# A change to a kernel

A Trainium2 kernel in raw Bass. Each change is traced through the code before it is run; then its result is given, and at the end why.

## The inputs

From the reference program:

~~~python
D_MODEL = 1024
BATCH = 1
SEQ = 256
DEPTH = 1
LRU_WIDTH = 512
LRU_BLOCKS = 8
LRU_BD = LRU_WIDTH // LRU_BLOCKS
LRU_C = 8.0
CONV_W = 4
DIFF_HEADS = 4
DIFF_HD = 64
DIFF_QBLK = 128
SWA_HEADS = 8
SWA_KV_HEADS = 2
SWA_GROUP = SWA_HEADS // SWA_KV_HEADS
SWA_HD = 64
WINDOW = 128
SWA_BLK = WINDOW
N_BRANCHES = 3
BRANCH_WIDTH = 512
REL_BUCKETS = 32
REL_MAX_DIST = 128
N_ATTN_HEADS = DIFF_HEADS + SWA_HEADS
N_EXPERTS = 32
TOP_K = 4
D_FF = 1024
SWIGLU_LIMIT = 7.0
SWIGLU_ALPHA = 1.702
MOE_BLK = 128
NORM_EPS = 1e-6
NEG_INF = -1e30
IN_SPLITS = (LRU_WIDTH, LRU_WIDTH,
             DIFF_HEADS * 2 * DIFF_HD, DIFF_HEADS * 2 * DIFF_HD, DIFF_HEADS * 2 * DIFF_HD,
             SWA_HEADS * SWA_HD, SWA_KV_HEADS * SWA_HD, SWA_KV_HEADS * SWA_HD,
             N_BRANCHES * D_MODEL)
IN_WIDTH = sum(IN_SPLITS)
MEM_LEN = 256
SSM_WIDTH = 512
SSM_GROUP = 16
SSM_GROUPS = SSM_WIDTH // SSM_GROUP
SSM_STATE = 64
DSA_HEADS = 8
DSA_HEAD_DIM = 64
IDX_HEADS = 4
IDX_DIM = 64
def setup_inputs(seed=0):
    out = dict(first_inputs(seed))
    for name, value in second_inputs(seed + 1).items():
        if name != "x":
            out[name + "_2"] = value
    return out
def setup_inputs(seed=0):
    import zlib
    import numpy as np
    out = dict(_drawn_inputs(seed))
    spreads = {}
    factors = {'norm_mix': 3.009,
     'lru_ba': 8.0,
     'lru_bx': 8.0,
     'diff_qnorm': 3.5,
     'diff_knorm': 8.0,
     'diff_subln': 3.221,
     'swa_qnorm': 6.079,
     'swa_knorm': 4.982,
     'swa_sinks': 5.72,
     'b1': 4.225,
     'b2': 5.015,
     'g_mem_2': 8.0,
     'lam_re_2': 200.0,
     'c_re_2': 175.616,
     'g_q_2': 30.292,
     'g_k_2': 28.281,
     'g_qm_2': 8.0,
     'g_km_2': 8.0,
     'b_expert_2': 34.092,
     'lam_im_2': 64.0,
     'log_dt_2': 64.0,
     'b_re_2': 64.0,
     'b_im_2': 64.0,
     'c_im_2': 64.0,
     'w_glu_2': 4.536,
     'g_ffn_2': 6.79,
     'b_group_2': 8.0}
    for name, (base, spread) in spreads.items():
        noise = np.random.default_rng([zlib.crc32(name.encode()), seed]).standard_normal(out[name].shape)
        drawn = base * np.exp(spread * noise) if base else spread * noise
        out[name] = jnp.asarray(drawn.astype(out[name].dtype))
    for name, factor in factors.items():
        out[name] = (out[name] * factor).astype(out[name].dtype)
    return out
~~~

## The kernel

This version passes the check below. Parts that the changes do not touch are left out, as marked.

~~~python
import math
from contextlib import ExitStack
import numpy as np
import concourse.bass as bass
from concourse import mybir
ALU = mybir.AluOpType
ACT = mybir.ActivationFunctionType
F32 = mybir.dt.float32
I32 = mybir.dt.int32
AX = mybir.AxisListType.X
NSLOT = 10
RING = 8
# ... lines 13 to 47 left out
    def wait_ge(self, sem, value):
        if self.met.get(id(sem), 0) < value:
            self.e.wait_ge(sem, value)
            self.met[id(sem)] = value
# ... lines 52 to 59 left out
    def mark(self):
        return (self.sem, self.n)
def bc(ap, axis, shape):
    return ap.unsqueeze(axis).to_broadcast(shape)
# ... lines 64 to 74 left out
def build(nc, a, out, ctx):
    sem = lambda name: ctx.enter_context(nc.semaphore(name))
    s_pe, s_act, s_dve, s_pool = (sem(n) for n in ("s_pe", "s_act", "s_dve", "s_pool"))
    s_w = [sem(f"s_w{i}") for i in range(NSLOT)]
    s_x, s_c, s_c2, s_cv, s_vr, s_b, s_gb, s_g, s_wa = (
        sem(n) for n in ("s_x", "s_c", "s_c2", "s_cv", "s_vr", "s_b", "s_gb", "s_g", "s_wa"))
# ... lines 81 to 88 left out
    small = ctx.enter_context(nc.sbuf_tensor("small", [128, 108], F32))
    psum = ctx.enter_context(nc.psum_tensor("ps", [128, 4096], F32))
    banks = [psum[:, 512 * i:512 * i + 512] for i in range(8)]
    gd = nc.dram_tensor("bias_rows", (12, 384), F32).ap()
    pe, act, dve, pool, got, wts, slot, bank = (Marks(0) for _ in range(8))
    read = Marks((s_pe, 0))
    px, py, psp, pr = Marks(0), Marks(0), Marks(0), Marks(0)
    tables = (pe, act, dve, pool, got, wts, slot, bank, read, px, py, psp, pr)
    def A(off, *shape, part=None):
        n = int(np.prod(shape))
        return cut(ar[:, off:off + n] if part is None else ar[part[0]:part[1], off:off + n], shape)
    def RG_(i, off, *shape):
        n = int(np.prod(shape))
        if i >= RING:
            return A(MORE[i - RING] + off, *shape)
        return cut(ring[:, i * SLOT + off:i * SLOT + off + n], shape)
    def ps(*name):
        return banks[bank[name if len(name) > 1 else name[0]]]
# ... lines 107 to 109 left out
    X, XN, HT, Y, GMo, GFo, KMTo, VMo, CST, VCo, COL = (
        10832, 12880, 14928, 16976, 19024, 20048, 21072, 22096, 23120, 23760, 23888)
    MORE = (GMo, 6736)
    XV, XNV, YV = A(X, 2, 1024), A(XN, 2, 1024), A(Y, 2, 1024)
    HV = A(HT, 8, 256)
    GM, GF = A(GMo, 1024), A(GFo, 1024)
    KMT, VM = A(KMTo, 4, 256), A(VMo, 2, 512)
    ident, j8, ones, iota, upper = (A(CST + 128 * i, 128) for i in range(5))
    VC = A(VCo, 128)
# ... lines 119 to 126 left out
    b_router, sinks, nsink, mod = cols(32), cols(8), cols(8), cols(2, 16)
    A1, A2, cc, sp, spt, halfb = cols(8), cols(8), cols(8), cols(4), cols(4), cols(8)
    lam, g8, ssx, rx = cols(4), cols(1), cols(2), cols(2)
    ssm_, rm = cols(2), cols(2)
    POS = cols(2)
    cg = cols(16)
    craw, gmem = cg[:, 0:8], cg[:, 8:16]
    st_ = [small[:, 16 * i:16 * i + 16] for i in range(2)]
    nrm = small[:, 32:92]
# ... lines 136 to 138 left out
    vecs = [("b_ada0", r8(a["b_ada"][0, 0:2048]), 16),
# ... lines 140 to 143 left out
            ("lam", r8(a["lru_lambda"][0]), 4), ("g_mix", r8(a["g_mix_2"][0]), 8),
            ("g_ffn", r8(a["g_ffn_2"][0]), 8),
            ("d_skip", r8(a["d_skip_2"][0]), 4), ("subln", r8(a["diff_subln"][0]), 1),
            ("g_qm", r8(a["g_qm_2"][0]), 1), ("g_km", r8(a["g_km_2"][0]), 1),
# ... lines 148 to 152 left out
    NROW = row_at[0]
    vcol = lambda name, i=0, n=1: VC[:, rows[name] + i:rows[name] + i + n]
    VR = A(0, 128)
    OH, MK, GS, REL = A(128, 384, part=(0, 32)), A(512, 384, part=(0, 12)), A(896, 384, part=(0, 12)), A(
        1280, 12, part=(0, 32))
    LAMV, LJ = A(1296, 4, 64), A(1552, 2, 64)
# ... lines 159 to 165 left out
    B2, CT = A(HT, 1024, part=(32, 64)), A(HT + 1024, 256, part=(32, 64))
    MRG = [A(GMo + 128 * i, 128) for i in range(2)]
    DQ, DK, DV, SQ = (RG_(4, 1024 * i, 2, 512) for i in range(4))
# ... lines 169 to 181 stand in the diff
    HGR, ATB = A(2048, 8, 64), A(2560, 8, 128)
    ACB, YG_ = A(3584, 4, 256), A(4608, 4, 512)
    SB = A(6656, 1024).rearrange("p (e i b s) -> p e i b s", e=4, i=2, b=2)
# ... lines 185 to 208 left out
    LB = [RG_(3, 512 * i, 4, 128) for i in range(2)]
    LC = [RG_(3, 1024 + 512 * i, 4, 128) for i in range(2)]
    BD = [RG_(3, 2048 + 512 * i, 16, 2, 16) for i in range(2)]
    CR, CI = RG_(3, 3072, 4, 128), RG_(3, 3584, 4, 128)
    U, RT, QM = RG_(6, 0, 4, 256), RG_(6, 1024, 2, 896), RG_(6, 2816, 2, 512)
    S5S = ((ring, 3 * SLOT + 2048, 6 * SLOT + 1024), (ar, XN, Y))
    W5 = [[cut(m[:, o:o + 1024], (4, 256)) for o in (o0, o0 + 1024, o1, o1 + 1024)] for m, o0, o1 in S5S]
    YG, SGT = W5[0][2], W5[0][3]
    TC = RG_(6, 3072, 4, 256)
# ... lines 218 to 228 left out
    w_in, w_in2 = kpn(a["w_in"][0]), kpn(a["w_in_2"][0])
    w_ada = kpn(a["w_ada"][0])
# ... lines 231 to 236 stand in the diff
        held, turn, count = [None] * NSLOT, {}, [0] * NSLOT
        def fetch(name, src, *shape, lane):
            k = turn.get(lane, 0)
            turn[lane] = k + 1
            i = lane[k % len(lane)]
            if held[i] is not None:
                q.wait_ge(done, pe[("free",) + held[i]])
                if held[i][0] in ("w1", "w2"):
                    q.wait_ge(s_px, px[("free",) + held[i]])
                    q.wait_ge(s_py, py[("free",) + held[i]])
            q.e.dma_start(RG_(i, 0, *shape), src).then_inc(sems[i], 16)
            count[i] += 16
            held[i] = tag + name
            slot[tag + name], wts[tag + name] = i, count[i]
        def rest(name, src, *shape):
            q.e.dma_start(RG_(held.index(tag + name), SLOT // 2, *shape), src).then_inc(s_rest, 16)
        return fetch, rest
    def sync(q):
        fetch, rest = fetcher(q, s_w, s_pe)
        d1 = (0, 1, 2, 3)
        def ada(p, h):
            fetch(("ada", p, h), w_ada[:, :, 1024 * p + 512 * h:1024 * p + 512 * h + 512], 8, 512, lane=d1)
        def gate(c):
            fetch(("gate", 1, c), w_in[:, :, 3328 + 512 * c:3840 + 512 * c], 8, 512, lane=d1)
# ... lines 261 to 269 stand in the diff
        for name, c0, n in (("xr", 0, 512), ("gr", 512, 512), ("dq", 1024, 512), ("dk", 1536, 512),
                            ("dv", 2048, 512), ("sq", 2560, 512), ("skv", 3072, 256)):
            fetch((name,), w_in[:, :, c0:c0 + n], 8, n, lane=d1)
# ... lines 273 to 281 left out
        ada(4, 1)
        for h in range(2):
            fetch(("wo", 1, h), kpn(a["w_out"][0])[:, :, HALF(h)], 8, 512, lane=d1)
        ada(5, 0)
        ada(5, 1)
        m1 = (7, 4, 5, 6, 0, 1, 2, 3)
        q.wait_ge(s_pe, pe["br", 1, 1, 1])
        q.wait_ge(s_dve, dve["od"])
        for u in range(NE):
            w1, w2 = a["w1"][0, u], a["w2"][0, u]
            for c in range(4):
                fetch(("w1", u, c), w1[256 * c:256 * c + 256, :].rearrange("(p r) n -> p r n", r=2), 2, 2048,
                      lane=m1)
# ... lines 295 to 300 stand in the diff
            fetch((name,), w_in2[:, :, c0:c0 + n], 8, n, lane=d2)
        q.wait_ge(s_dve, dve["x2", 1])
# ... lines 303 to 306 left out
        got["lam"] = 48
        q.e.dma_start(BR, a["b_re_2"][0].rearrange("(j q) p h -> (q p) j h", q=2)).then_inc(s_bb, 16)
        q.e.dma_start(BI, a["b_im_2"][0].rearrange("(j q) p h -> (q p) j h", q=2)).then_inc(s_bb, 16)
        fetch(("u",), w_in2[:, :, 0:512], 8, 512, lane=d2)
# ... lines 311 to 319 left out
        got["bc"] = k
        def up(n, h, lane):
            w = (a["w_up_ssm_2"], a["w_up_dsa_2"], a["w_up_mem_2"])[n][0]
            fetch(("up", n, h), kpn(w)[:, :, HALF(h)], 4, 512, lane=lane)
        def out2(h, lane):
            fetch(("wo", 2, h), kpn(a["w_out_2"][0])[:, :, HALF(h)], 8, 512, lane=lane)
        for c in range(6):
            fetch(("gate", 2, c), w_in2[:, :, 1988 + 512 * c:2500 + 512 * c], 8, 512, lane=d2)
# ... lines 328 to 361 left out
        for h, tb in ((0, 0), (0, 1), (1, 0), (1, 1)):
            q.wait_ge(s_dve, dve["sum", 2, NE // 4 - 1, 0, tb, h])
            q.e.dma_start(out[0, 128 * tb:128 * tb + 128, HALF(h)], XV[:, tb, HALF(h)]).then_inc(s_out, 16)
        q.wait_ge(s_out, 64)
    class Tensor:
        def __init__(self, t, sems, tag=()):
            self.t, self.sems, self.tag, self.held, self.turn = t, sems, tag, {}, {}
        def claim(self, *name, lane=ALL):
            name = name if len(name) > 1 else name[0]
            k = self.turn.get(lane, 0)
            self.turn[lane] = k + 1
            i = lane[k % len(lane)]
            if i in self.held:
                self.t.wait_ge(*read[self.held[i]])
            self.held[i] = name
            bank[name] = i
            return banks[i]
        def weights(self, *name):
            name = self.tag + name
            self.t.wait_ge(self.sems[slot[name]], wts[name])
            return slot[name]
        def free(self, *name):
            pe[("free",) + self.tag + name] = self.t.n
        def sums(self, o, pairs):
            for i, (l, r) in enumerate(pairs):
                ins = self.t.e.matmul(o, l, r, start=(i == 0), stop=(i == len(pairs) - 1))
            return self.t(ins)
# ... lines 389 to 402 left out
    def tensor_ada(t, w, p, h, lane=ALL):
        W = RG_(w.weights("ada", p, h), 0, 8, 512)
# ... lines 405 to 411 left out
        w.free("ada", p, h)
    def tensor_ada_out(t, w, p, h, lane=ALL):
        b = w.claim("mod", p, h, lane=lane)
        t.wait_ge(s_dve, dve["mr", p, h])
        if p in (2, 5):
            for j in range(4):
                ins = t.e.matmul(b[:, TB(j)], ident[:, 32 * j:32 * j + 1].to_broadcast([128, 128]),
                                 (MR if p == 2 else MRG)[h], start=True, stop=True)
            pe["mod", p, h] = t(ins)
        else:
            pe["mod", p, h] = t(t.e.transpose(b[:, 0:128], MR[h], ident))
    def tensor_start(t, w):
        e = t.e
        t.wait_ge(s_c, 16)
# ... lines 426 to 455 stand in the diff
        for k in ks:
            b = w.claim(name, k)
            for tb in range(2):
                ins = t.e.transpose(b[:, TB(tb)], (XNV if src is None else src)[:, tb, TB(k)], ident)
            pe[name, k] = t(ins)
    def tensor_turned(t, w, name, tb, src):
        t.wait_ge(s_dve, dve["scaled", name, tb])
        for g in range(2):
            b = w.claim(name, tb, g)
            for i in range(4):
                ins = t.e.transpose(b[:, TB(i)], src[:, tb, TB(4 * g + i)], ident)
            pe[name, tb, g] = t(ins)
    def proj_f(t, w, name):
        W = RG_(w.weights(name), 0, 8, 512)
        for f in range(4):
            b = w.claim(name, f)
            pe[name, f] = w.sums(b[:, 0:256], [(W[:, k, TB(f)], HV[:, k, :]) for k in range(8)])
        w.free(name)
    def proj_r(t, w, name, n, after=None):
        W = RG_(w.weights(name), 0, 8, n)
        for tb in range(2):
# ... lines 477 to 479 left out
            pe[name, tb] = w.sums(b[:, 0:n], [(HV[:, k, TB(tb)], W[:, k, :]) for k in range(8)])
        w.free(name)
    def gate_half(t, w, blk, i):
        c, tb, half = i // 4, i // 2 % 2, i % 2
        if half == 0:
            w.claim("gate", blk, c, tb, lane=FILL)
        W = RG_(w.weights("gate", blk, c), 0, 8, 512)
# ... lines 487 to 489 left out
        if half == 1:
            pe["gate", blk, c, tb] = t(ins)
            if tb == 1:
                w.free("gate", blk, c)
    def turned(t, w, name, src, n):
        for c in range(n):
            b = w.claim(name, c, lane=REST)
            for tb in range(2):
                ins = t.e.transpose(b[:, TB(tb)], src[:, tb, TB(c)], ident)
            pe[name, c] = t(ins)
    def turn_p(t, w, blk, u, maps, kc):
        t.wait_ge(s_dve, dve["p", blk, u])
        b = w.claim("pt", blk, u, lane=(6,))
        for n, (i, c) in enumerate([(i, c) for i in maps for c in range(kc)]):
            ins = t.e.transpose(b[:, TB(n)], P[u % 2][:, i, TB(c)], ident)
        pe["pt", blk, u] = t(ins)
    def tensor_dense1(t, w):
        e = t.e
        t.wait_ge(s_dve, dve["xn"])
        tensor_features(t, w, "h1", ks=range(4))
        tensor_ada_out(t, w, 1, 1)
# ... lines 511 to 522 stand in the diff
        t.wait_ge(s_wa, got["wa"])
        for c in range(4):
            t.wait_ge(s_dve, dve["xc", c])
            for i, W in enumerate((WA, WX)):
                b = w.claim("lru", c, i)
                pe["lru", c, i] = w.sums(b[:, 0:256], [(W[:, c, :], XC[:, c, :])])
        proj_r(t, w, "dv", 512)
        proj_r(t, w, "sq", 512)
# ... lines 531 to 596 left out
    def tensor_out(t, w, blk):
# ... lines 598 to 602 left out
        t.wait_ge(s_act, act["mt", blk])
        W = [RG_(w.weights("wo", blk, h), 0, 8, 512) for h in range(2)]
        for tb in range(2):
# ... lines 606 to 614 left out
    TL1, TL2, HL, YL = (4, 5, 6), (3, 4, 5), (0, 1, 2), (6, 7)
# ... lines 616 to 641 left out
    def tensor_route(t, w, m, W, n, cap):
        b = w.claim("rt", m)
        t.wait_ge((s_rt, s_r2)[m - 1], got["rt", m])
# ... lines 645 to 670 left out
    def turned_picks(t, b, u, passes):
        for i, n in enumerate(passes):
            for tb in range(2):
                ins = t.e.transpose(b[:, TB(2 * i + tb)], SWB[:, n, tb, :, :].rearrange("p d s -> p (d s)"), ident)
        return ins
    def gather_pair(t, w, b, p, h, ks):
        e = 2 * p % 4
        for k in ks:
            n = w.sums(b[:, TB(k)], [(XNV[:, tb, TB(4 * h + k)], SB[:, e:e + 2, 0, tb, :]) for tb in range(2)])
        return n
    def gather_weights(t, w, u, lane):
        b = w.claim("swt", 2, u, lane=lane)
        t.wait_ge(s_dve, dve["sel", 2, u])
        for tb in range(2):
            ins = t.e.transpose(b[:, TB(tb)], SWB2[:, 0, tb, :], ident)
        pe["swt", 2, u] = t(ins)
    def gather_rows(t, w, u, lane):
        t.wait_ge(s_dve, dve["pick", 2, u])
        t.wait_ge(s_act, act["rows", 2])
        for h in range(2):
            b = w.claim("hg", 2, u, h, lane=lane)
            for k in range(4):
                pe["hg", 2, u, h, k] = w.sums(b[:, TB(k)], [(XNV[:, tb, TB(4 * h + k)], SB2[u % 2][:, tb, :])
# ... lines 694 to 697 left out
    def spread(t, w, u, lane):
        t.wait_ge(s_act, act["yg", 2, u, 0])
        for tb in range(2):
# ... lines 701 to 706 stand in the diff
        t.wait_ge(s_dve, dve["pick", 1, 1])
        t.wait_ge(s_act, act["rows", 1])
# ... lines 709 to 759 left out
        for u in range(NE):
# ... lines 761 to 876 left out
            px["l2", u] = x.n
            py["l2", u] = y.n
# ... lines 879 to 884 stand in the diff
        for tb in range(2):
            tensor_turned(t, w, "h3", tb, XNV)
        t.wait_ge(s_ssm, got["lam"])
        b = w.claim("lr")
        e.transpose(b[:, 0:16], lr, ident[0:16, 0:16])
        pe["lr"] = t(e.transpose(b[:, 16:32], li, ident[0:16, 0:16]))
        proj_r(t, w, "kqi", 452, "h3")
        proj_r(t, w, "q2", 512)
        def index(tb):
            for pr in range(2):
                for i in range(2):
                    r = slice(64 * i, 64 * i + 64)
                    b = w.claim("ix", tb, pr, i, lane=REST)
                    pe["ix", tb, pr, i] = w.sums(b[:, 0:256], [(QIT[r, pr, TB(tb)], KIT[r, :])])
# ... lines 899 to 913 left out
        for i in range(2):
# ... lines 915 to 920 left out
            t.wait_ge(s_bc, got["bc"])
# ... lines 922 to 1006 left out
        W = RG_(w.weights("glu"), 0, 4, 512)
# ... lines 1008 to 1092 left out
    def sync_past1(q):
        p_pe, p_act, p_dve, p_w = past_sems[0]
        with Region(q, 1, None) as r:
            r.e.dma_start(B1P, a["b1"][0]).then_inc(s_pb, 16)
            fetch, _ = fetcher(r, p_w, p_pe, ("past1",))
# ... lines 1098 to 1102 left out
    def sync_past2(q):
        p_pe, p_act, p_dve, p_w = past_sems[1]
        with Region(q, 2, None) as r:
            fetch, _ = fetcher(r, p_w, p_pe, ("past2",))
# ... lines 1107 to 1246 left out
    def mean_root(v, ss, width, name):
        dve["ms", name] = v(v.own.tensor_scalar(ss, ss, 1.0 / width, 1e-6, ALU.mult, ALU.add))
        v.wait_ge(s_act, act["root", name])
    def scaled_rows(v, dst, src, r):
        for tb in range(2):
            n = v(v.own.tensor_scalar(dst[:, tb, :], src[:, tb, :], r[:, tb:tb + 1], None, ALU.mult))
        return n
    def scaled_block(v, name, tb, dst, src):
        ss, r = ssx[:, tb:tb + 1], rx[:, tb:tb + 1]
        v.wait_ge(s_act, act["sq", name, tb])
# ... lines 1257 to 1273 left out
    def features(v, name, dst, A_, B_):
        for k in range(8):
            v.wait_ge(s_pe, pe[name, k])
            b = ps(name, k)[:, 0:256]
            if B_ is None:
                n = v(v.own.tensor_scalar(dst[:, k, :], b, A_[:, k:k + 1], None, ALU.mult))
            else:
                n = v(v.own.tensor_scalar(dst[:, k, :], b, A_[:, k:k + 1], B_[:, k:k + 1], ALU.mult, ALU.add))
            read[name, k] = v.mark()
        dve[name] = n
    def turned_v(v, name, dst, n, gain, after=None):
        for c in range(n):
            v.wait_ge(s_pe, pe[name, c] if after is None else after)
            k = v(v.own.tensor_scalar(dst[:, c, :], ps(name, c)[:, 0:256], gain, None, ALU.mult))
            read[name, c] = v.mark()
        return k
# ... lines 1290 to 1293 left out
    def vector_ada_out(v, p, h):
        v.wait_ge(s_pe, pe["mod", p, h])
        b = ps("mod", p, h)
        if p in (2, 5):
            v.wait_ge(s_gb, 32)
            g = (GM if p == 2 else GF)[:, HALF(h)]
            v(v.own.tensor_tensor(g, b[:, :], g, ALU.add))
        else:
            c = (p % 3) * 8 + 4 * h
            v(v.own.tensor_tensor(mod[:, p // 3, c:c + 4], b[:, 0:128:32],
                                  vcol("b_ada0" if p < 3 else "b_ada3", c, 4), ALU.add))
        read["mod", p, h] = v.mark()
    def vector_scale(v, A_, nm, p):
        v(v.own.scalar_tensor_tensor(out=A_, in0=mod[:, p, 8:16], scalar=1.0, in1=vcol(nm, 0, 8),
                                     op0=ALU.add, op1=ALU.mult))
    def vector_start(v):
        v.wait_ge(s_pe, pe["cg"])
        dve["cg"] = v(v.own.tensor_copy(cg, ps("cg")[:, 0:16]))
        read["cg"] = v.mark()
        v.wait_ge(s_act, act["c"])
# ... lines 1314 to 1350 stand in the diff
        vector_scale(v, A1, "norm_mix", 0)
    def vector_constants(v):
        v(v.own.tensor_scalar(halfb, vcol("ba", 0, 8), 0.5, None, ALU.mult))
        dve["halfb"] = v.n
        v.wait_ge(s_act, act["spt"])
        v(v.own.tensor_scalar(sp, vcol("lam", 0, 4), -1.0, 0.0, ALU.mult, ALU.max))
        v(v.own.tensor_tensor(sp, sp, spt, ALU.add))
        v(v.own.tensor_scalar(sp, sp, -4.0, None, ALU.mult))
        v(v.own.tensor_tensor(lam[:, 2:3], lam[:, 0:1], lam[:, 1:2], ALU.subtract))
        v(v.own.tensor_scalar(lam[:, 3:4], lam[:, 2:3], -1.0, -LAMBDA_INIT, ALU.mult, ALU.add))
        v(v.own.tensor_scalar(g8, vcol("subln"), 1.0 - LAMBDA_INIT, None, ALU.mult))
    def vector_softmax(v, blk, u, nk, scale, sink):
        st = st_[u % 2]
        v.wait_ge(s_pe, pe["s", blk, u])
        if blk == 1:
            n = u % 4
            bias = (bc(R[:, n, 0:nk][:, ::-1], 1, [128, 2, nk]) if u < 8 else
# ... lines 1368 to 1372 left out
            v(v.own.scalar_tensor_tensor(out=biased, in0=pair(1, u)[:, :, 0:nk], scalar=scale, in1=bias,
# ... lines 1374 to 1376 left out
            v(v.own.tensor_reduce(st[:, 0:2], biased, AX, ALU.max))
            scale = 1.0
        else:
            v(v.own.tensor_reduce(st[:, 0:2], pair(blk, u)[:, :, 0:nk], AX, ALU.max))
        if sink is None:
            dve["nb", blk, u] = v(v.own.tensor_scalar(st[:, 2:4], st[:, 0:2], -scale, None, ALU.mult))
        else:
            v(v.own.scalar_tensor_tensor(out=st[:, 2:4], in0=st[:, 0:2], scalar=-scale, in1=nsink[:, sink:sink + 2],
                                         op0=ALU.mult, op1=ALU.min))
            dve["nb", blk, u] = v(v.own.tensor_tensor(st[:, 8:10], sinks[:, sink:sink + 2], st[:, 2:4], ALU.add))
    def vector_weights(v, blk, u, nk, sink):
# ... lines 1388 to 1391 left out
        v(v.own.reciprocal(st[:, 6:8], st[:, 4:6]))
        for i in range(2):
            n = v(v.own.tensor_scalar(p[:, i, 0:nk], p[:, i, 0:nk], st[:, 6 + i:7 + i], None, ALU.mult))
# ... lines 1395 to 1402 stand in the diff
            v(v.own.tensor_scalar(x, XR[:, c, :], vcol("conv_w", 12 + c), vcol("conv_b", c), ALU.mult, ALU.add))
            for tap in range(3):
                d = 3 - tap
                dve_n = v(v.own.scalar_tensor_tensor(out=x[:, d:256], in0=XR[:, c, 0:256 - d],
                                                     scalar=vcol("conv_w", tap * 4 + c), in1=x[:, d:256],
# ... lines 1408 to 1410 left out
        v(v.own.scalar_tensor_tensor(out=XR, in0=XR, scalar=1.0, in1=bc(sp, 2, [128, 4, 256]),
                                     op0=ALU.add, op1=ALU.mult))
        dve["rg"] = v.n
        v(v.own.scalar_tensor_tensor(out=XC, in0=IG, scalar=1.0, in1=XC, op0=ALU.add, op1=ALU.mult))
        v.wait_ge(s_act, act["aa"])
        v(v.own.tensor_tensor(IG, AA, AA, ALU.mult))
        dve["mult"] = v(v.own.scalar_tensor_tensor(out=XR, in0=IG, scalar=1.0, in1=XR, op0=ALU.add, op1=ALU.mult))
        junk = A(Y, 32, 64)
        v.wait_ge(s_act, act["dk"])
        v(v.own.tensor_tensor(junk, DQK, DQK, ALU.mult))
        v(v.own.tensor_reduce(nrm[:, 0:32], junk, AX, ALU.add))
# ... lines 1422 to 1425 left out
        v(v.own.tensor_reduce(nrm[:, 32:48], junk[:, 0:16, :], AX, ALU.add))
        v(v.own.tensor_tensor(junk[:, 0:4, :], sk3, sk3, ALU.mult))
        v(v.own.tensor_reduce(nrm[:, 48:52], junk[:, 0:4, :], AX, ALU.add))
# ... lines 1429 to 1486 left out
        o3, j3 = (z.rearrange("p b (h w) -> p (b h) w", w=128) for z in (OTK, RG_(5, 2048, 2, 512)))
# ... lines 1488 to 1500 left out
        for tb in range(2):
# ... lines 1502 to 1531 left out
        v(v.own.scalar_tensor_tensor(out=RK, in0=rk, scalar=1.0, in1=SEL[m - 1], op0=ALU.add, op1=ALU.mult))
# ... lines 1533 to 1581 left out
    def vector_spread(v, u):
        order = [(tb, h) for tb in range(2) for h in range(2)]
        if u == NE // 4 - 1:
            order = [(tb, h) for h in range(2) for tb in range(2)]
        for tb, h in order:
            v.wait_ge(s_pe, pe["sp", 2, u, 0, tb, h])
            o = XV[:, tb, HALF(h)]
            dve["sum", 2, u, 0, tb, h] = v(v.own.tensor_tensor(o, ps("sp", 2, u, 0, tb, h)[:, :], o, ALU.add))
            read["sp", 2, u, 0, tb, h] = v.mark()
    def vector_quarters(v, u):
        v.wait_ge(s_pe, pe["sp", 1, u])
        v.wait_ge(s_ps, psp[u])
        for tb in range(2):
            for h in range(2):
                o, b = YV[:, tb, HALF(h)], ps("sp", 1, u, 2 * tb + h)[:, :]
                if u == 0:
                    v(v.own.tensor_copy(o, b))
# ... lines 1599 to 1604 stand in the diff
        v(v.own.memset(E, LOW))
        v.wait_ge(s_pe, pe["rt", 1, 1])
        v.wait_ge(s_b, got["b"])
        b = ps("rt", 1)[:, 0:128].rearrange("p (b n) -> p b n", b=2)[:, :, 0:32]
        v(v.own.tensor_tensor(E[:, :, 0:32], b, bc(b_router, 1, [128, 2, 32]), ALU.add))
        read["rt", 1] = v.mark()
        for tb in range(2):
# ... lines 1612 to 1614 left out
        for tb in range(2):
# ... lines 1616 to 1619 left out
        v(v.own.tensor_reduce(SM, CMB, AX, ALU.add))
        v(v.own.reciprocal(SM, SM))
        dve["cmb", 1] = v(v.own.tensor_tensor(CMB, CMB, bc(SM, 2, [128, 2, 32]), ALU.mult))
# ... lines 1623 to 1636 left out
        for u in range(NE):
# ... lines 1638 to 1644 left out
            for n in range(4):
# ... lines 1646 to 1661 left out
                    v.wait_ge(s_py, py["at", u - 1, 3])
                o = ACB[:, n, :].rearrange("p (r q) -> p q r", r=2)
                dve["ac", u, n] = v(v.own.tensor_tensor(o, lin.rearrange("p (q r) -> p q r", r=2),
# ... lines 1665 to 1670 stand in the diff
        v(v.own.tensor_scalar(k, k, MAGIC, None, ALU.add))
        v(v.own.tensor_scalar(k, k, MAGIC, None, ALU.subtract))
        for cst in (C1, C2, C3):
            v(v.own.scalar_tensor_tensor(out=ang, in0=k, scalar=-cst, in1=ang, op0=ALU.mult, op1=ALU.add))
        return v(v.own.tensor_scalar(ang, ang, 3.1415925, -3.1415925, ALU.min, ALU.max))
    def vector_dense2(v):
        for tb in range(2):
            v(v.own.tensor_tensor(YV[:, tb, :], YV[:, tb, :], GF, ALU.mult))
            dve["x2", tb] = v(v.own.tensor_tensor(XV[:, tb, :], XV[:, tb, :], YV[:, tb, :], ALU.add))
        for tb in range(2):
            scaled_block(v, "h3", tb, XNV, XV)
        for tb in range(2):
            features_block(v, "h3", tb, vcol("g_mix", 0, 8), None)
# ... lines 1684 to 1697 left out
        v.wait_ge(s_pos, got["pos"])
        v(v.own.tensor_copy(PR, PRI.bitcast(I32)))
        own = KD
        v(v.own.tensor_tensor(own, PR.rearrange("p (b q) -> p b q", b=2), bc(ident, 1, [128, 2, 128]), ALU.mult))
        v(v.own.tensor_reduce(POS, own, AX, ALU.add))
        for tb in range(2):
# ... lines 1704 to 1735 left out
        def rotate(h0, n):
            lo, hi = r4[:, :, h0:h0 + n, 0:32], r4[:, :, h0:h0 + n, 32:64]
            w1, w2 = (NJ[:, 896 * i:896 * i + 64 * n].rearrange("p (b h w) -> p b h w", b=2, w=32) for i in range(2))
            cs, sn = (bc(z, 2, [128, 2, n, 32]) for z in (CS, SN))
            v(v.own.tensor_tensor(w1, lo, sn, ALU.mult))
            v(v.own.tensor_tensor(w2, hi, sn, ALU.mult))
            v(v.own.tensor_tensor(lo, lo, cs, ALU.mult))
            v(v.own.tensor_tensor(lo, lo, w2, ALU.subtract))
            v(v.own.tensor_tensor(hi, hi, cs, ALU.mult))
            v(v.own.tensor_tensor(hi, hi, w1, ALU.add))
# ... lines 1746 to 1755 left out
        ss = nrm[:, 16:34]
# ... lines 1757 to 1798 left out
        def turn_in(c):
            m, o0, o1 = S5S[c % 2]
            step = (o1 - o0) // 256
# ... lines 1802 to 1877 left out
        for tb in range(2):
# ... lines 1879 to 1886 left out
    def vector_moe2(v):
# ... lines 1888 to 1891 left out
        v.wait_ge(s_r2, got["rt", 2])
# ... lines 1893 to 1896 left out
        for tb in range(2):
# ... lines 1898 to 1900 left out
        for tb in range(2):
# ... lines 1902 to 1908 left out
        for tb in range(2):
# ... lines 1910 to 1914 left out
        for tb in range(2):
# ... lines 1916 to 1951 left out
    def root(s, ss, name):
        s.wait_ge(s_dve, dve["ms", name])
        act["root", name] = s(s.own.activation(ss, ss, ACT.Sqrt))
    def root_block(s, name, tb, ready, junk):
        s.wait_ge(s_dve, ready)
        act["sq", name, tb] = s(s.own.activation(junk[:, tb, :], XV[:, tb, :], ACT.Square,
                                                 accum_out=ssx[:, tb:tb + 1]))
        root(s, ssx[:, tb:tb + 1], (name, tb))
    def squares(s, name, src, junk, ss):
        for tb in range(2):
            n = s(s.own.activation(junk[:, tb, :], src[:, tb, :], ACT.Square, accum_out=ss[:, tb:tb + 1]))
        act["sq", name] = n
    def scalar_start(s):
        e = s.e
        e.dma_start(CGR[0:8, :], r8(a["c"][0])).then_inc(s_cv, 16)
# ... lines 1967 to 1978 stand in the diff
            for o in range(0, 128, width):
# ... lines 1980 to 1985 stand in the diff
        few = [(REL, a["rel_bias"]), (OH, a["consts"][0:32, 384:768]), (MK, a["consts"][0:12, 768:1152]),
               (b_router, a["b_router"][0:1, :].partition_broadcast(128)),
               (LAMV, a["diff_lambda"][0:1].partition_broadcast(128)),
               (sinks, a["swa_sinks"][0:1, :].partition_broadcast(128))]
        for dst, src in few:
            e.dma_start(dst, src).then_inc(s_b, 16)
        got["b"] = 16 * len(few)
        s.wait_ge(s_pool, pool["wax"])
        k = 0
        for W, nm in ((WA, "lru_wa"), (WX, "lru_wx")):
            for hf in range(2):
                r = slice(64 * hf, 64 * hf + 64)
# ... lines 1998 to 2011 stand in the diff
        s.wait_ge(s_dve, dve["lam"])
        s(s.own.activation(lam[:, 0:2], lam[:, 0:2], ACT.Exp))
        act["spt"] = s(s.own.activation(spt, spt, ACT.Ln, bias=1.0))
        e.dma_start(gd, GS).then_inc(s_g, 16)
# ... lines 2016 to 2018 left out
        got["rt", 1] = 16
# ... lines 2020 to 2022 left out
    def scalar_rows(s, name, dst, n=512):
        for tb in range(2):
            s.wait_ge(s_pe, pe[name, tb])
            k = s(s.own.activation(dst[:, tb, :], ps(name, tb)[:, 0:n], ACT.Copy))
            read[name, tb] = s.mark()
        act[name] = k
    def scalar_gate(s, blk, g):
        c, tb = g // 2, g % 2
        s.wait_ge(s_pe, pe["gate", blk, c, tb])
        n = s(s.own.activation(GATE[c][:, tb, :], ps("gate", blk, c, tb)[:, :], ACT.Tanh, scale=0.5))
# ... lines 2033 to 2035 left out
    def scalar_exps(s, blk, u, nk, scale, sink):
# ... lines 2037 to 2054 left out
    def scalar_mt(s, blk):
        for k in range(8):
            s.wait_ge(s_pe, pe[f"mt{blk}", k])
# ... lines 2058 to 2060 left out
    def scalar_dense1(s):
        for name, dst in (("xr", XR), ("gr", GRT)):
# ... lines 2063 to 2081 left out
        for tb in range(2):
# ... lines 2083 to 2104 left out
        for tb in range(2):
            root_block(s, "h2", tb, dve["x1", tb, 1], YV)
        k = 16
        for dst, src in ((GQ, a["g_q_2"][0:1, :].partition_broadcast(128)),
                         (GK, a["g_k_2"][0:1, :].partition_broadcast(128)), (INV, a["consts"][:, 1408:1440])):
            s.e.dma_start(dst, src).then_inc(s_pos, 16)
# ... lines 2111 to 2143 left out
    def scalar_gather_pair(s, p, h):
# ... lines 2145 to 2148 left out
        act["hg", 1, p, h] = s(s.own.activation(HGB[p % 2][:, 4 * h:4 * h + 4, :],
                                                ps("hg", 1, p, h).rearrange("p (k s) -> p k s", k=4), ACT.Copy))
        read["hg", 1, p, h] = s.mark()
    def scalar_rest(s, u):
# ... lines 2153 to 2156 left out
        act["rest", u] = s(s.own.activation(HGR, ps("hr", u).rearrange("p (k s) -> p k s", k=8), ACT.Copy))
        read["hr", u] = s.mark()
    def scalar_gather_weights(s, u):
# ... lines 2160 to 2162 left out
        s(s.own.activation(SWT2[u % 2][:, 0:1, :], ps("swt", 2, u)[:, 0:256].rearrange("p (i q) -> p i q", i=1),
                           ACT.Copy))
        read["swt", 2, u] = s.mark()
    def scalar_gather(s, u, l1):
        scalar_gather_weights(s, u)
        for h in range(2):
            s.wait_ge(s_pe, pe["hg", 2, u, h, 3])
            if u > 1:
                s.wait_ge(s_pe, l1(u - 2))
            n = s(s.own.activation(HGB[u % 2][:, 4 * h:4 * h + 4, :],
# ... lines 2173 to 2178 stand in the diff
        for tb in range(2):
            n = s(s.own.activation(CMB[:, tb, :], E[:, tb, 0:32], ACT.Exp, bias=NM[:, tb:tb + 1]))
        act["cmb", 1] = n
# ... lines 2182 to 2187 left out
        def sigmoid(u, n):
            glu, _, sg = TM[n % 2]
            s.wait_ge(s_dve, dve["glu", u, n])
            act["sg", u, n] = s(s.own.activation(sg, glu, ACT.Sigmoid, scale=1.702))
        def evict(u, n):
# ... lines 2193 to 2199 left out
            act["yg", 1, u, n] = s(s.own.activation(YG_[:, n, :], ps("l2", u, n)[:, :], ACT.Copy))
            read["l2", u, n] = s.mark()
        for u in range(NE):
# ... lines 2203 to 2220 left out
            evict(u, 1)
            turned_act(s, u, 3, (3,))
# ... lines 2223 to 2228 stand in the diff
            s.wait_ge(s_pe, pe["at", u, k])
        elif k == 2:
# ... lines 2231 to 2237 left out
        for i, n in enumerate(passes):
            o = ATB.rearrange("p (s r) n -> p r s n", s=4)[:, :, :, 32 * n:32 * n + 32]
            m = s(s.own.activation(o, ps("at", u, k)[:, 256 * i:256 * i + 256].rearrange(
                "p (r s n) -> p r s n", r=2, s=4), ACT.Copy))
        read["at", u, k] = s.mark()
        act["at", u, k] = m
    def scalar_dense2(s):
        e = s.e
        for tb in range(2):
# ... lines 2247 to 2259 left out
        for tb in range(2):
# ... lines 2261 to 2268 left out
        def turn(name, dst, n):
            for c in range(n):
                s.wait_ge(s_pe, pe[name, c])
                o = dst if n == 1 else dst[:, c, :]
                k = s(s.own.activation(o, ps(name, c)[:, 0:256], ACT.Copy))
                read[name, c] = s.mark()
            return k
# ... lines 2276 to 2352 left out
        for tb in range(2):
# ... lines 2354 to 2356 left out
        for tb in range(2):
# ... lines 2358 to 2361 left out
        for tb in range(2):
# ... lines 2363 to 2390 left out
    def gpsimd(g):
# ... lines 2392 to 2400 left out
        while n < 256:
# ... lines 2402 to 2408 left out
            step = min(16, 512 // n)
# ... lines 2410 to 2482 left out
~~~

## The check

Each version is built for the chip and then run in the instruction-level simulator with its race detector on. The run must end, and the outputs must be finite and agree with the reference within bounds. A version can fail by a data race, a semaphore race, a deadlock, NaN or inf, wrong values, a read of memory that it has not written, or a refusal by the build. The simulator fills memory that was never written with NaN and refuses most reads of bytes that still belong to an earlier tile.

## Change 1, to the kernel above

~~~diff
--- before.py
+++ after.py
@@ -169,13 +169,15 @@
     DQK = RG_(4, 0, 32, 64)
     SQT, SK2, KT2, OTK = RG_(4, 0, 4, 256), RG_(4, 1024, 2, 256), RG_(4, 1536, 2, 256), RG_(4, 3072, 2, 512)
     XR, XC, IG, AA = (RG_(5, 1024 * i, 4, 256) for i in range(4))
-    KM, KMJ = RG_(5, 2048, 2, 512), RG_(5, 3072, 2, 512)
     R, GRT = RG_(6, 0, 12, 256), RG_(6, 3072, 4, 256)
     QT, KT = A(XN, 4, 256), A(XN + 1024, 4, 256)
     P = [A(Y + 512 * i, 2, 256) for i in range(2)]
     PT = [A(Y + 1024 + 512 * i, 4, 128) for i in range(2)]
     MG, MT = A(Y, 2, 1024), A(XN, 8, 256)
-    MEMT = A(Y, 8, 256)
+    memory_rows = lambda: RG_(slot["mem",], 0, 2, 1024)
+    memory_junk = lambda: RG_(slot["mem",], 2048, 2, 1024)
+    memory_features = lambda: RG_(slot["mem",], 2048, 8, 256)
+    memory_keys = lambda: [RG_(slot["mem",], 1024 * i, 2, 512) for i in range(2)]
     OTMP = [A(2048 + 512 * i, 512) for i in range(2)]
     XS = A(0, 2, 1024)
     HGB = [A(1024 * i, 8, 128) for i in range(2)]
@@ -231,6 +233,7 @@
     wkv = kpn(a["w_mem_kv_2"][0])
     LATE = {1: (2, 1), 5: (3, 0), 9: (3, 1)}
     LATE_BIAS = 14
+    MEMORY = 21
     HALF = lambda h: slice(512 * h, 512 * h + 512)
     TB = lambda tb: slice(128 * tb, 128 * tb + 128)
     def fetcher(q, sems, done, tag=()):
@@ -261,9 +264,6 @@
         def branch(n):
             for h in range(2):
                 fetch(("br", n, h), kpn(a["w_branch"][0, n])[:, :, HALF(h)], 4, 512, lane=d1)
-        fetch(("mem",), a["mem_2"][0].rearrange("(b p) d -> p b d", p=128), 2, 1024, lane=d1)
-        for h in range(2):
-            fetch(("kv", h), wkv[:, :, HALF(h)], 8, 512, lane=d1)
         for p in range(2):
             for h in range(2):
                 ada(p, h)
@@ -295,6 +295,11 @@
             for g in range(2):
                 fetch(("w2", u, g), w2[512 * g:512 * g + 512, :].rearrange("(s p r) n -> p s r n", s=2, r=2),
                       2, 2, 1024, lane=m1)
+            if u == MEMORY:
+                fetch(("mem",), a["mem_2"][0].rearrange("(b p) d -> p b d", p=128), 2, 1024, lane=m1)
+            if u in (MEMORY + 2, MEMORY + 3):
+                h = u - MEMORY - 2
+                fetch(("kv", h), wkv[:, :, HALF(h)], 8, 512, lane=m1)
         sync_past1(q)
         d2 = (0, 1, 2)
         for name, c0, n in (("kqi", 1024, 452), ("q2", 512, 512), ("qm", 1476, 512)):
@@ -426,30 +431,17 @@
         t.wait_ge(s_cv, 32)
         b = w.claim("cg")
         pe["cg"] = t(e.transpose(b[:, 0:16], CGR, ident[0:16, 0:16]))
-        MX = RG_(w.weights("mem"), 0, 2, 1024)
-        t.wait_ge(s_dve, dve["mn"])
-        for k in range(8):
-            b = w.claim("mt", k)
-            for tb in range(2):
-                ins = e.transpose(b[:, TB(tb)], MX[:, tb, TB(k)], ident)
-            pe["mt", k] = t(ins)
-        w.free("mem")
-        t.wait_ge(s_dve, dve["mt"])
-        for h in range(2):
-            W = RG_(w.weights("kv", h), 0, 8, 512)
-            for tb in range(2):
-                b = w.claim("kv", h, tb)
-                pe["kv", h, tb] = w.sums(b[:, :], [(MEMT[:, k, TB(tb)], W[:, k, :]) for k in range(8)])
-            w.free("kv", h)
-        t.wait_ge(s_vr, got["vr"])
-        b = w.claim("vc")
-        pe["vc"] = t(e.transpose(b[:, 0:NROW], VR[0:NROW, :], ident[0:NROW, 0:NROW]))
-        t.wait_ge(s_b, got["b"])
-        b = w.claim("gs")
-        pe["gs"] = w.sums(b[0:12, 0:384], [(REL, OH)])
         chunks = [(p, h) for p in range(2) for h in range(2)]
         for n, (p, h) in enumerate(chunks):
             tensor_ada(t, w, p, h)
+            if n == 0:
+                t.wait_ge(s_vr, got["vr"])
+                b = w.claim("vc")
+                pe["vc"] = t(e.transpose(b[:, 0:NROW], VR[0:NROW, :], ident[0:NROW, 0:NROW]))
+            if n == 1:
+                t.wait_ge(s_b, got["b"])
+                b = w.claim("gs")
+                pe["gs"] = w.sums(b[0:12, 0:384], [(REL, OH)])
             if n:
                 tensor_ada_out(t, w, *chunks[n - 1])
     def tensor_features(t, w, name, src=None, ks=range(8)):
@@ -511,12 +503,6 @@
         tensor_features(t, w, "h1", ks=range(4, 8))
         t.wait_ge(s_dve, dve["h1"])
         proj_f(t, w, "xr")
-        t.wait_ge(s_dve, dve["km"])
-        for c in range(4):
-            b = w.claim("kmt", c)
-            for tb in range(2):
-                ins = e.transpose(b[:, TB(tb)], KM[:, tb, TB(c)], ident)
-            pe["kmt", c] = t(ins)
         proj_f(t, w, "gr")
         proj_r(t, w, "dq", 512)
         proj_r(t, w, "dk", 512)
@@ -701,6 +687,30 @@
             for h in range(2):
                 b = w.claim("sp", 2, u, 0, tb, h, lane=lane)
                 pe["sp", 2, u, 0, tb, h] = w.sums(b[:, :], [(SWT2[u % 2][:, 0, TB(tb)], YG2[:, HALF(h)])])
+    def tensor_memory(t, w, step):
+        if step == 1:
+            t.wait_ge(s_dve, dve["mn"])
+            for k in range(8):
+                b = w.claim("mt", k, lane=TL1)
+                for tb in range(2):
+                    ins = t.e.transpose(b[:, TB(tb)], memory_rows()[:, tb, TB(k)], ident)
+                pe["mt", k] = t(ins)
+        if step in (2, 3):
+            h = step - 2
+            t.wait_ge(s_dve, dve["mt"])
+            W = RG_(w.weights("kv", h), 0, 8, 512)
+            for tb in range(2):
+                b = w.claim("kv", h, tb, lane=TL1)
+                pe["kv", h, tb] = w.sums(b[:, :], [(memory_features()[:, k, TB(tb)], W[:, k, :]) for k in range(8)])
+            w.free("kv", h)
+        if step == 4:
+            t.wait_ge(s_dve, dve["km"])
+            for c in range(4):
+                b = w.claim("kmt", c, lane=TL1)
+                for tb in range(2):
+                    ins = t.e.transpose(b[:, TB(tb)], memory_keys()[0][:, tb, TB(c)], ident)
+                pe["kmt", c] = t(ins)
+            w.free("mem")
     def tensor_moe1(t, w):
         e = t.e
         tensor_route(t, w, 1, WR1, 32, 128)
@@ -879,6 +889,7 @@
             for g in range(2):
                 w.free("w2", u, g)
                 px["free", "w2", u, g], py["free", "w2", u, g] = x.n, y.n
+            tensor_memory(t, w, u - MEMORY)
         spread1(NE - 1, counts[NE - 1])
     def tensor_dense2(t, w):
         e = t.e
@@ -1314,37 +1325,17 @@
         v(v.own.scalar_tensor_tensor(out=cc, in0=cc, scalar=1.0, in1=craw, op0=ALU.add, op1=ALU.mult))
         v(v.own.tensor_scalar(cc, cc, 0.5, None, ALU.mult))
         dve["cb"] = v(v.own.tensor_copy(CB, bc(cc, 2, [128, 8, 32])))
-        MX = RG_(slot["mem",], 0, 2, 1024)
-        v.wait_ge(s_act, act["sq", "mem"])
-        mean_root(v, ssm_, 1024.0, "mem")
-        v(v.own.reciprocal(rm, ssm_))
-        dve["mn"] = scaled_rows(v, MX, MX, rm)
-        features(v, "mt", MEMT, gmem, None)
         v.wait_ge(s_act, act["sq", "x"])
         mean_root(v, ssx, 1024.0, "x")
         v(v.own.reciprocal(rx, ssx))
         dve["xn"] = scaled_rows(v, XNV, XV, rx)
-        v.wait_ge(s_act, act["kv"])
-        k3, j3 = (z.rearrange("p b (h w) -> p (b h) w", w=128) for z in (KM, KMJ))
-        ss = nrm[:, 0:8]
-        v(v.own.tensor_tensor(j3, k3, k3, ALU.mult))
-        v(v.own.tensor_reduce(ss, j3, AX, ALU.add))
-        mean_root(v, ss, 128.0, "km")
-        v(v.own.reciprocal(ss, ss))
-        dve["km"] = v(v.own.tensor_tensor(k3, k3, bc(ss, 2, [128, 8, 128]), ALU.mult))
-        v.wait_ge(s_pe, pe["vc"])
-        dve["vc"] = v(v.own.tensor_copy(VC[:, 0:NROW], ps("vc")[:, 0:NROW]))
-        read["vc"] = v.mark()
-        v.wait_ge(s_b, got["b"])
-        v.wait_ge(s_pe, pe["gs"])
-        dve["gs"] = v(v.own.tensor_tensor(GS, ps("gs")[0:12, 0:384], MK, ALU.add))
-        read["gs"] = v.mark()
-        v(v.own.tensor_scalar(nsink, sinks, -1.0, None, ALU.mult))
-        v(v.own.tensor_tensor(LJ, LAMV[:, 0:4:2, :], LAMV[:, 1:4:2, :], ALU.mult))
-        dve["lam"] = v(v.own.tensor_reduce(lam[:, 0:2], LJ, AX, ALU.add))
         chunks = [(p, h) for p in range(2) for h in range(2)]
         for n, (p, h) in enumerate(chunks):
             vector_ada(v, p, h)
+            if n == 0:
+                v.wait_ge(s_pe, pe["vc"])
+                dve["vc"] = v(v.own.tensor_copy(VC[:, 0:NROW], ps("vc")[:, 0:NROW]))
+                read["vc"] = v.mark()
             if n:
                 vector_ada_out(v, *chunks[n - 1])
         vector_ada_out(v, *chunks[-1])
@@ -1395,8 +1386,14 @@
         dve["p", blk, u] = n
     def vector_dense1(v):
         features(v, "h1", HV, A1, mod[:, 0, 0:8])
+        v.wait_ge(s_b, got["b"])
+        v.wait_ge(s_pe, pe["gs"])
+        dve["gs"] = v(v.own.tensor_tensor(GS, ps("gs")[0:12, 0:384], MK, ALU.add))
+        read["gs"] = v.mark()
+        v(v.own.tensor_scalar(nsink, sinks, -1.0, None, ALU.mult))
+        v(v.own.tensor_tensor(LJ, LAMV[:, 0:4:2, :], LAMV[:, 1:4:2, :], ALU.mult))
+        dve["lam"] = v(v.own.tensor_reduce(lam[:, 0:2], LJ, AX, ALU.add))
         vector_constants(v)
-        turned_v(v, "kmt", KMT, 4, vcol("g_km"))
         for c in range(4):
             v.wait_ge(s_act, act["xr", c])
             x = XC[:, c, :]
@@ -1599,6 +1596,25 @@
                 else:
                     v(v.own.tensor_tensor(o, b, o, ALU.add))
                 read["sp", 1, u, 2 * tb + h] = v.mark()
+    def vector_memory(v, step):
+        if step == 0:
+            v.wait_ge(s_act, act["sq", "mem"])
+            mean_root(v, ssm_, 1024.0, "mem")
+            v(v.own.reciprocal(rm, ssm_))
+            dve["mn"] = scaled_rows(v, memory_rows(), memory_rows(), rm)
+        if step == 1:
+            features(v, "mt", memory_features(), gmem, None)
+        if step == 2:
+            v.wait_ge(s_act, act["kv"])
+            k3, j3 = (z.rearrange("p b (h w) -> p (b h) w", w=128) for z in memory_keys())
+            ss = nrm[:, 0:8]
+            v(v.own.tensor_tensor(j3, k3, k3, ALU.mult))
+            v(v.own.tensor_reduce(ss, j3, AX, ALU.add))
+            mean_root(v, ss, 128.0, "km")
+            v(v.own.reciprocal(ss, ss))
+            dve["km"] = v(v.own.tensor_tensor(k3, k3, bc(ss, 2, [128, 8, 128]), ALU.mult))
+        if step == 4:
+            turned_v(v, "kmt", KMT, 4, vcol("g_km"))
     def vector_moe1(v):
         features_block(v, "h2", 1, A2, mod[:, 1, 0:8])
         vector_ada(v, 5, 0)
@@ -1665,6 +1681,7 @@
                                                         sg.rearrange("p (q r) -> p q r", r=2), ALU.mult))
                 if n == 0 and u == LATE_BIAS:
                     biases()
+            vector_memory(v, u - MEMORY)
         vector_quarters(v, NE - 1)
     def vector_angles(v, ang, k):
         v(v.own.tensor_scalar(k, ang, 1.0 / TWO_PI, None, ALU.mult))
@@ -1967,12 +1984,6 @@
         e.dma_start(CGR[8:16, :], r8(a["g_mem_2"][0])).then_inc(s_cv, 16)
         e.dma_start(A(CST, 384), a["consts"][:, 0:384]).then_inc(s_c, 16)
         e.dma_start(XV, a["x"][0].rearrange("(b p) d -> p b d", p=128)).then_inc(s_x, 16)
-        s.wait_ge(s_dve, dve["cg"])
-        act["c"] = s(s.own.activation(cc, craw, ACT.Tanh, scale=0.5))
-        MX = RG_(slot["mem",], 0, 2, 1024)
-        s.wait_ge(s_w[slot["mem",]], wts["mem",])
-        squares(s, "mem", MX, YV, ssm_)
-        root(s, ssm_, "mem")
         k = 0
         for name, src, n in vecs:
             width = 64 if name in ("dqn", "dkn", "sqn", "skn") else 128
@@ -1980,6 +1991,8 @@
                 e.dma_start(VR[rows[name]:rows[name] + n, o:o + width], src).then_inc(s_vr, 16)
                 k += 16
         got["vr"] = k
+        s.wait_ge(s_dve, dve["cg"])
+        act["c"] = s(s.own.activation(cc, craw, ACT.Tanh, scale=0.5))
         s.wait_ge(s_x, 16)
         squares(s, "x", XV, XNV, ssx)
         root(s, ssx, "x")
@@ -1998,14 +2011,6 @@
                 e.dma_start(W[r, :, r], a[nm][0].rearrange("(c h) i j -> h i c j", h=2)[hf]).then_inc(s_wa, 16)
                 k += 16
         got["wa"] = k
-        for h, dst in ((0, KM), (1, VM)):
-            for tb in range(2):
-                s.wait_ge(s_pe, pe["kv", h, tb])
-                n = s(s.own.activation(dst[:, tb, :], ps("kv", h, tb)[:, :], ACT.Copy))
-                read["kv", h, tb] = s.mark()
-            if h == 0:
-                act["kv"] = n
-                root(s, nrm[:, 0:8], "km")
         s.wait_ge(s_dve, dve["vc"])
         s(s.own.activation(spt, vcol("lam", 0, 4), ACT.Abs))
         s(s.own.activation(spt, spt, ACT.Exp, scale=-1.0))
@@ -2173,6 +2178,20 @@
                                    ps("hg", 2, u, h)[:, :].rearrange("p (k s) -> p k s", k=4), ACT.Copy))
             read["hg", 2, u, h] = s.mark()
         act["hg", 2, u] = n
+    def scalar_memory(s, step):
+        if step == 0:
+            s.wait_ge(s_w[slot["mem",]], wts["mem",])
+            squares(s, "mem", memory_rows(), memory_junk(), ssm_)
+            root(s, ssm_, "mem")
+        if step in (2, 3):
+            h = step - 2
+            for tb in range(2):
+                s.wait_ge(s_pe, pe["kv", h, tb])
+                n = s(s.own.activation((memory_keys()[0], VM)[h][:, tb, :], ps("kv", h, tb)[:, :], ACT.Copy))
+                read["kv", h, tb] = s.mark()
+            if h == 0:
+                act["kv"] = n
+                root(s, nrm[:, 0:8], "km")
     def scalar_moe1(s):
         scalar_rows1(s, 0)
         s.wait_ge(s_dve, dve["nm", 1])
@@ -2223,6 +2242,7 @@
             scalar_turned(s, u, 3)
             for n in (2, 3):
                 evict(u, n)
+            scalar_memory(s, u - MEMORY)
         s.e.dma_start(PRI.bitcast(I32), a["positions_2"][0:1, :].partition_broadcast(128)).then_inc(s_pos, 16)
     def turned_act(s, u, k, passes):
         if k < 2:
~~~

### Trace

1. The hunks, in diff order.
 - Views: `KM`, `KMJ`, `MEMT` go. `memory_rows`, `memory_junk`, `memory_features`, `memory_keys` view the ring slot of `mem`.
 - `MEMORY = 21`.
 - Sync: `mem` and the two `kv` fetches leave lane `d1` and join lane `m1` at u = 21, 23, 24.
 - `tensor_start`: the memory block goes; `vc` and `gs` move inside the ada loop (n = 0, n = 1).
 - `tensor_dense1`: the `kmt` transposes go.
 - `tensor_memory` is added on banks `TL1` and called at the end of each expert.
 - `vector_start`: memory work goes; `vc` moves into the loop; `gs`, `nsink`, `LJ` and `lam` move to `vector_dense1` after `features(v, "h1", ...)`.
 - `vector_memory` is added and called per expert.
 - `scalar_start`: memory work goes and `act["c"]` moves below the vector-row DMAs. `scalar_memory` is added and called per expert.

2. Layout of the new views. A slot holds 8 x 512 = 4096 fp32 columns. Rows occupy 0..2047; junk and features occupy 2048..4095; keys occupy 0..1023 and their junk 1024..2047. Does anything overwrite live data? Features come after `pe["mt", k]`, which follows `dve["mn"]`, which follows the squares on ScalarE, so junk is dead. Keys are written after `pe["kv", 0, tb]`, and PE has by then transposed all the rows. This ordering closes.

3. Moved `vc`. Tensor claims its bank after `tensor_ada(0, 0)`. Vector reads it right after `vector_ada(v, 0, 0)` and before `vector_ada_out(v, 0, 0)`, which uses `vcol`. The writer precedes the first reader, with `s_pe` waited. `scalar_start` waits on `dve["vc"]` later. No trouble here.

4. Moved `act["c"]`. The scalar queue first issues the row DMAs into `VR`, then waits `dve["cg"]`. Vector's `cg` copy waits `pe["cg"]`, which needs the constants and `CGR` transfers, whose issues come earlier on that scalar queue. No cycle.

5. Moved `gs`: is its bank given up in time? Tensor claims it with `b = w.claim("gs")` at n = 1, lane `ALL`. Release is `read["gs"] = v.mark()`, now in `vector_dense1` after
 `features(v, "h1", HV, A1, mod[:, 0, 0:8])`, which for k = 0..7 does `v.wait_ge(s_pe, pe[name, k])`.
 So the `gs` bank is released only after Vector has seen `pe["h1", 7]`.

6. Claims on the tensor queue in the default lane after `gs`:
 - n = 1: `mod` (0,0);
 - n = 2: `mod` (0,1);
 - n = 3: `mod` (1,0);
 - `tensor_dense1`: `h1` 0, 1, 2, 3;
 - `tensor_ada_out(t, w, 1, 1)`: `mod` (1,1);
 - `h1` 4, 5, 6, 7.
 That is twelve claims up to `h1` 7, before counting anything `tensor_ada` claims in its unprinted lines. `claim` takes `i = lane[k % len(lane)]`, and `banks` has eight entries, matching the eight PSUM banks in the Trainium skill's PSUM page.
 The definition of `ALL` is left out. Any lane of at most eight distinct banks returns to `gs`'s bank by the eighth claim after it. With eight banks and no ada claims, that is `mod` (1,1); with one claim per ada call it is `h1` 2.

7. What does that claim do? `if i in self.held: self.t.wait_ge(*read[self.held[i]])`, with `held[i]` equal to `"gs"`, waits on `s_dve` for the mark of `gs`. If it lands on `mod` (1,1) or any `h1` claim, PE stalls before the matching `pe["h1", k]`: even `mod` (1,1) precedes `h1` 4..7. Vector waits on those `h1` marks before reaching the `gs` read. PE waits on Vector and Vector waits on PE.
 Could an earlier claim take the bank before `h1` starts? It would block PE there too, since Vector's `gs` read still lies past the `h1` reads. The earlier order read `gs` in `vector_start`, where it depended only on work before the ada loop. The cycle holds for every schedule.

8. Does another increment of `s_dve` meet the wait? Marks are cumulative counts of Vector's own instructions, and the mark taken after `gs` exceeds everything before it. Vector is stopped below that count, so the wait cannot be met.

9. The `m1` lane: `m1 = (7, 4, 5, 6, 0, 1, 2, 3)`, six fetches per expert. Expert 0 uses k = 0..5, expert 10 uses 60..65, and expert 21 uses 126..131. Then `mem` has k = 132, 132 % 8 = 4, slot 0. Expert 22 uses 133..138. Expert 23 starts at 139 (slot 6), and k = 140 is `("w1", 23, 1)`, slot 0 again.
 There `q.wait_ge(done, pe[("free",) + held[i]])` has `held[0] = ("mem",)`. The only `w.free("mem")` is in `tensor_memory` with step 4, at the end of expert 25.

10. Can PE reach expert 25 without `("w1", 23, 1)`? Its weights arrive only through that fetch, which the sync queue holds behind the wait; `kv` 0 (k = 145) is behind it as well, and step 2 needs it. The printed lines cannot reach step 4. This is a second cycle, met later.

11. Remaining places, briefly. `dve["lam"]` now comes after `features` on Vector; Scalar waits for it in `scalar_start`, and Vector's next Scalar dependency, `act["spt"]`, follows `lam`, so that pair alone has no cycle. `KMT` and `VM` lie inside the range of slot 8 (`GMo` + 4096 = 23120); users of that slot are in left-out lines and do not bear on the verdict.

12. Weighing. The first fault met is the `gs` bank: PE re-claims it on the way through `mod` (1,1) and the `h1` transposes, while Vector releases it only after all eight. Expert 23's wait on the `mem` slot would stop the run as well. Neither depends on timing, and neither produces a race or a value before the stop. The forecast is a deadlock in the opening phase.

Verdict before the run: it deadlocks (chance of passing: 3 in 100).

### Result

The version deadlocked.

~~~text
DeadlockException: Deadlock detected!
simulate(): machine quiescent with 42 timeline(s) still parked — deadlock:
  core 0 I-1493: parked on SemWait { wait: SyncWait { sync_type: semaphore, id: 102, ant_name: Some("s_dve"), wait_mode: sem_ge_imm, wait_value: Some(27), wait_reg: None }, receive_overhead_ns: 29 }
~~~

## Trying a fix

Steps 5 to 7 found it: `s_dve` 27 is the mark of `gs`. With one count per left-out `vector_ada`, likely, the h1 reads take 19 to 26. Steps 9 and 10 found the second cycle, slot 0 held by `mem`. The patch reads `gs` at n = 1 and takes that slot out of `m1`.

~~~diff
--- before.py
+++ after.py
@@ -298,4 +298,6 @@
             if u == MEMORY:
                 fetch(("mem",), a["mem_2"][0].rearrange("(b p) d -> p b d", p=128), 2, 1024, lane=m1)
+                n = m1.index(slot["mem",])
+                m1 = m1[n + 1:] + m1[:n]
             if u in (MEMORY + 2, MEMORY + 3):
                 h = u - MEMORY - 2
@@ -1337,4 +1339,9 @@
                 dve["vc"] = v(v.own.tensor_copy(VC[:, 0:NROW], ps("vc")[:, 0:NROW]))
                 read["vc"] = v.mark()
+            if n == 1:
+                v.wait_ge(s_b, got["b"])
+                v.wait_ge(s_pe, pe["gs"])
+                dve["gs"] = v(v.own.tensor_tensor(GS, ps("gs")[0:12, 0:384], MK, ALU.add))
+                read["gs"] = v.mark()
             if n:
                 vector_ada_out(v, *chunks[n - 1])
@@ -1387,8 +1394,4 @@
     def vector_dense1(v):
         features(v, "h1", HV, A1, mod[:, 0, 0:8])
-        v.wait_ge(s_b, got["b"])
-        v.wait_ge(s_pe, pe["gs"])
-        dve["gs"] = v(v.own.tensor_tensor(GS, ps("gs")[0:12, 0:384], MK, ALU.add))
-        read["gs"] = v.mark()
         v(v.own.tensor_scalar(nsink, sinks, -1.0, None, ALU.mult))
         v(v.own.tensor_tensor(LJ, LAMV[:, 0:4:2, :], LAMV[:, 1:4:2, :], ALU.mult))
~~~

Vector now reads `gs` before any wait on h1. After `mem`, the lane is (1, 2, 3, 7, 4, 5, 6), still oldest first; `kv` 1 takes the slot of `kv` 0, and `w2` of expert 24 takes those of expert 23, freed at its end. Slot 0 waits for the `mem` release only in lane `d2`. The risks are a left-out expert schedule that needs more slots or shares the `TL1` banks differently, and a left-out user of small columns. Chance of passing: 66 in 100.

The patched version passed the check.

The pass confirms that the two parts of the patch, the lane and the place of the `gs` read, together clear the stop; neither was tested alone, and the patched version was not run on a chip. The patch cures both cycles. Vector now waits for `gs` inside the ada loop, so the move of this read into `vector_dense1` is given up, while `nsink` and `lam` stay moved. Slot 0 stays out of `m1` to the last expert, though the memory releases it after expert 25. The one count per `vector_ada` was a guess at left-out lines, and the match of count 27 with `gs` rests on it; the cycle in steps 5 to 7 does not.

## Why change 1 failed

The deciding rule comes from the code: `claim` waits for the mark of the read that empties the bank it takes again, so that read may not wait for work which PE issues behind the claim. Before the change, `gs` was read in `vector_start` ahead of the ada loop, and `mem` was freed in `tensor_start`, ahead of the expert loop. The fetch lane has the same rule: a slot held over several experts may not come round while the work that frees it still needs that fetch or one behind it. A chip would hang too (not run): the Trainium skill's page on debugging hangs lists unsatisfiable semaphore waits as a cause.

The trace in hindsight. The forecast was right, by the true cause. Steps 5 to 7 decided it, and they hold. Step 6 rested on the left-out `ALL` and `tensor_ada`, but covered both cases. The second cycle in steps 9 and 10 recounts correctly (k = 132 and 140 both give slot 0), but the failing run stopped earlier, so no run showed it alone. The patched version does not have it: after the fetch of `mem`, `m1` leaves out the memory's slot.

To carry over. When a read that releases a rotating bank moves later on one engine, count the claims the producing engine makes before that read, and check that none needs the bank before work the reader itself waits for. Do the same for a long-held buffer put into a rotating fetch lane.
